# A change to a kernel

A Trainium2 kernel in raw Bass. Each change is traced through the code before it is run; then its result is given, and at the end why.

## The inputs

From the reference program:

~~~python
D_MODEL = 1024
BATCH = 1
SEQ = 512
DEPTH = 1
D_MIX = D_MODEL
D_GROUP = D_MIX // 4
HEAD_DIM = 64
N_HEADS = D_GROUP // HEAD_DIM
Q_BLOCK = 128
RWKV_LORA = 32
CONV_WIDTH = 4
LRU_C = 8.0
RMS_EPS = 1e-6
GN_EPS = 64e-5
N_RWKV_SHIFT = 3 * D_GROUP + 2 * RWKV_LORA
N_IN = 14 * D_GROUP + N_HEADS + 2 * RWKV_LORA
DEPTH_2 = 2
GRID_W = 64
CTX_LEN = 256
N_MIXERS = 4
GROUP_W = D_MODEL // N_MIXERS
MIX_W = N_MIXERS * GROUP_W
N_FOURIER = GROUP_W // HEAD_DIM
N_DIFF = GROUP_W // HEAD_DIM
DIFF_QK = HEAD_DIM // 2
DIFF_V = HEAD_DIM
N_NA = GROUP_W // HEAD_DIM
NA_KH_MAX = 8
NA_KW = 16
N_GMLP = GROUP_W // HEAD_DIM
CHUNK = 128
D_FF = 2816
CONV_W = 3
ROPE_BASE = 10000.0
EPS = 1e-6
IN_W = GROUP_W + 3 * GROUP_W + 3 * GROUP_W + 2 * GROUP_W
_drawn_inputs = setup_inputs
def setup_inputs(seed=0):
    out = dict(first_inputs(seed))
    for name, value in second_inputs(seed + 1).items():
        if name != "x":
            out[name + "_2"] = value
    return out
def setup_inputs(seed=0):
    import zlib
    import numpy as np
    out = dict(_drawn_inputs(seed))
    spreads = {}
    factors = {'rwkv_w2': 8.0,
     'rwkv_a0': 4.527,
     'rwkv_a2': 4.866,
     'rwkv_k_k': 4.205,
     'rwkv_k_a': 3.335,
     'rwkv_ln_g': 4.309,
     'rwkv_ln_b': 8.0,
     'lru_b_a': 8.0,
     'lru_b_x': 8.0,
     'g_mix_2': 8.0,
     'g_ffn_2': 6.663,
     'diff_qn_2': 8.0,
     'diff_kn_2': 8.0,
     'diff_lam_2': 8.0,
     'diff_subln_2': 64.0,
     'na_qn_2': 8.0,
     'na_kn_2': 8.0,
     'na_rpb_2': 64.0,
     'gmlp_norm_2': 8.0,
     'gmlp_b_2': 8.0,
     'ffn_conv_b_2': 7.089}
    for name, (base, spread) in spreads.items():
        noise = np.random.default_rng([zlib.crc32(name.encode()), seed]).standard_normal(out[name].shape)
        drawn = base * np.exp(spread * noise) if base else spread * noise
        out[name] = jnp.asarray(drawn.astype(out[name].dtype))
    for name, factor in factors.items():
        out[name] = (out[name] * factor).astype(out[name].dtype)
    return out
~~~

## The kernel

This version passes the check below. Parts that the changes do not touch are left out, as marked.

~~~python
from contextlib import ExitStack
import numpy as np
import concourse.bass as bass
from concourse import mybir
F32 = mybir.dt.float32
F32R = mybir.dt.float32r
ALU = mybir.AluOpType
ACT = mybir.ActivationFunctionType
AX = mybir.AxisListType.X
ds = bass.ds
P = 128
D = 1024
KD = D // P
S = 512
C = 256
NT = S // P
# ... lines 17 to 31 left out
DECAY = float(np.exp(-0.5))
HALF = DECAY * CH / 2
FQ, FK, SQ, SK, RR, RK, RV, MISC, LX, GATE = 0, 2, 4, 6, 8, 10, 12, 14, 15, 17
N1F, N1T = 25, 4
ORDER = (LX, LX + 1, MISC, RK, RK + 1, RR, RR + 1, RV, RV + 1, GATE + 6, GATE + 7, FQ, FQ + 1,
# ... lines 37 to 43 stand in the diff
    pairs = 0
    def unit(j):
        if j < len(ORDER):
            stream.append(("unit", N1T + j))
    for j in range(N_STEADY):
        unit(j + 1)
    unit(N_STEADY + 1)
    for g in range(2):
        for r in range(PER_GROUP):
            unit(N_STEADY + g * PER_GROUP + r + 2)
# ... lines 54 to 72 left out
for _table, _entries in (
        (CONST, (("ident", P), ("ones", P), ("block32", P), ("block64", P), ("rope_swap", P),
# ... lines 75 to 106 left out
        self.sem = ctx.enter_context(nc.semaphore(name))
        self.n = 0
        self.base = 0
    def up(self, instruction, by=1):
        instruction.then_inc(self.sem, by)
        self.n += by
        return self.n
def start_phase(K):
    for s in K.signals.values():
        s.base = s.n
# ... lines 117 to 138 left out
    K.met.n = goal
    start_phase(K)
def arena(K, ctx, name, shape, dtype=F32):
# ... lines 142 to 150 left out
def keep_warm(K, pe, bank, n):
    for _ in range(n):
        pe.matmul(bank[:, :], const(K, "ones"), K.cst[:, 0:S], start=True, stop=True)
def const(K, name, rows=slice(0, P)):
    if name in CONST:
        a, b = CONST[name]
        return K.cst[rows, a:b]
    a, b = CONST_FIRST[name]
    return K.cst_first[rows, a:b]
def rounded(K, name, n=0):
    at = (("ident", "causal_add", "head_row").index(name) + n) * P
    return K.cst_round[:, at:at + P]
def prm(K, name, col=0, n=1, rows=slice(0, P)):
    a = PRM[name][0] + col
    return K.prm[rows, a:a + n]
def row(K, name, first=0, n=G):
    a = ROW[name][0] + first
    return K.rows_first[:, a:a + n] if a < ROWS_FIRST else K.rows[:, a - ROWS_FIRST:a - ROWS_FIRST + n]
def stream_weights(K, n_units):
    @K.block.sync
    def _(sp):
        for j in range(RING):
            if j == 1:
                for n in range(4):
                    sp.wait_ge(K.x_slice[n].sem, 16)
                sp.wait_ge(K.signals["loaded"].sem, 32)
# ... lines 177 to 185 left out
def first_norm(K, src, dst, t, rstd, gain):
# ... lines 187 to 197 left out
        rstd_ready.up(act.activation(rstd, rstd, ACT.Exp, scale=-0.5))
# ... lines 199 to 204 left out
    def _(pe):
        pe.wait_ge(K.signals["loaded"].sem, K.signals["loaded"].n)
# ... lines 207 to 209 left out
    def _(dve):
# ... lines 211 to 216 left out
        dve.wait_ge(K.signals["loaded"].sem, K.signals["loaded"].n)
# ... lines 218 to 227 left out
def finish_norm(K, src, dst, parts, t, rstd, extra=None, warm=0, free=None):
# ... lines 229 to 275 left out
def split_moving(K, src, dst, w, units=range(KD)):
# ... lines 277 to 298 left out
def split_high(K, act, i, j, guard=True):
# ... lines 300 to 322 left out
        split_high(K, act, 0, 0, guard=False)
# ... lines 324 to 328 left out
def used_units(K, count, more, others=0):
# ... lines 330 to 357 left out
def unit_part(K, pe, q, j, moving, s, pace=None, order=range(KD), between=None):
# ... lines 359 to 364 left out
        mm = three_products(pe, K.ps[bank][:, 0:b - a], weights(K, q, k), tuple(m[:, k, a:b] for m in moving),
                            n == 0, n == KD - 1)
    return mm
def opening_part(K, pe, q, j, moving, s, part, pace=None):
# ... lines 369 to 374 left out
        mm = pe.matmul(K.ps[bank][:, 0:b - a], high, moving[part][:, k, a:b], start=(k == 0 and part == 0),
                       stop=(k == KD - 1 and part == 1), skip_group_check=True)
# ... lines 377 to 389 left out
def project(K, count, with_ctx, evac_main, evac_ctx, moving, waits=None, paired=False, gather=None, beside=None,
            ctx_units=KD, order=range(KD), between=None):
    main_free, ctx_free, lat_done = (K.signals[n] for n in ("main_free", "ctx_free", "lat_done"))
    square, gathered, added = (K.signals[n] for n in ("square", "gathered", "added"))
# ... lines 394 to 397 left out
    def _(pe):
        def unit(i, j):
# ... lines 400 to 409 left out
            if not opening:
                pe.wait_ge(main_free.sem, i * RING + (j + main_free.base + 1 - RING))
# ... lines 412 to 422 left out
    def _(dve):
        def add(n):
            entries = range(len(gather)) if n <= KD - 3 else [i for i in range(len(gather)) if gather[i][5]]
            for i in entries:
# ... lines 427 to 430 left out
                elif n >= 2 and i == entries[0]:
                    dve.wait_ge(gathered.sem, gathered.base + min(n - 1, KD - 3))
# ... lines 433 to 437 left out
        def unit(i, j):
# ... lines 439 to 447 left out
            evac_main(dve, i * RING + j, K.ps[j]).then_inc(main_free.sem, 1)
# ... lines 449 to 457 left out
    def _(act):
        def take_squares(n):
            if n == KD - 1:
                act.wait_ge(added.sem, added.base + closed)
            elif n >= 3:
                act.wait_ge(gathered.sem, gathered.base + n - 2)
# ... lines 464 to 482 left out
def softmax_attention(K, items, neg_lam=None, beside=None, dve_beside=None, act_beside=None,
# ... lines 484 to 486 left out
    scored, max_ready, exped, weighted, turned_up, turned_out, mixed, put = (K.signals[n] for n in (
# ... lines 488 to 491 left out
    with ExitStack() as ctx:
# ... lines 493 to 509 left out
        def _(pe):
# ... lines 511 to 531 left out
            def turn(t):
                if t == n_items - 1:
                    pe.wait_ge(exped.sem, exped.base + n_items * n_comp - 1)
                    keep_warm(K, pe, K.ps[score_bank(t - 1)], 2)
                if n_comp == 2:
                    pe.wait_ge(weighted.sem, weighted.base + t + 1)
                else:
                    pe.wait_ge(exped.sem, exped.base + t + 1)
                if t >= turn_banks:
                    pe.wait_ge(turned_out.sem, turned_out.base + t - turn_banks + 1)
                for b in range(items[t]["kw"] // P):
                    mm = pe.transpose(turn_tile(t, b * P, b * P + P),
                                      probs[:, t % depth, 0, b * P:b * P + P], const(K, "ident"))
                turned_up.up(mm)
            def mix(t):
                if t == n_items - 1:
                    keep_warm(K, pe, K.ps[score_bank(t - 1)], 1)
                pe.wait_ge(turned_out.sem, turned_out.base + t + 1)
# ... lines 550 to 612 left out
        def _(act):
            def exponentials(t):
                kw = items[t]["kw"]
                if t >= depth:
                    act.wait_ge(turned_up.sem, turned_up.base + t - depth + 1)
# ... lines 618 to 621 left out
            def copy_turned(t):
                act.wait_ge(turned_up.sem, turned_up.base + t + 1)
# ... lines 624 to 639 left out
def to_feature_major(K, y, tiles, put):
    turned_up, put_done = K.signals["turned_up"], K.signals["put"]
# ... lines 642 to 648 left out
    def _(dve):
        for u in range(2):
            dve.wait_ge(turned_up.sem, turned_up.base + u + 1)
# ... lines 652 to 656 left out
def forgetting_attention(K, p, v, recurrent, small):
    turn, turned, normalise, normal_act = finish_recurrence(K, p, recurrent, small)
# ... lines 659 to 679 left out
    softmax_attention(K, items, None, pe_beside, dve_beside, normal_act, end=False)
    start_phase(K)
def finish_recurrence(K, p, recurrent, small):
# ... lines 683 to 693 left out
    centred, squared, normal, y_done, y_turned, lam_ready, lam_exped = (K.signals[n] for n in (
        "centred", "y_squared", "normal", "y_done", "bank_up", "lam_ready", "lam_exped"))
    def turn(pe, t):
        if t in (10, 11):
            u = t - 10
            if u == 0:
                pe.wait_ge(y_done.sem, y_done.base + 1)
            for m in range(NT):
                mm = pe.transpose(K.ps[2 + u][:, m * P:m * P + P], y[:, m, u * P:u * P + P], const(K, "ident"))
            y_turned.up(mm)
# ... lines 704 to 708 left out
    def normalise(dve, t):
# ... lines 710 to 716 left out
        elif t == 4:
            dve.wait_ge(normal.sem, normal.base + 1)
# ... lines 719 to 741 left out
        elif t == 14:
            dve.wait_ge(lam_exped.sem, lam_exped.base + 1)
# ... lines 744 to 749 left out
    def normal_act(act, t):
        if t == 1:
            act.wait_ge(centred.sem, centred.base + 1)
            squared.up(act.activation(sqh, yh, ACT.Square))
        elif t == 3:
            act.wait_ge(centred.sem, centred.base + 2)
            link(act, K.act_step, act.activation(stats2, stats2, ACT.Ln, bias=K.gn_eps[:, 0:1], scale=1.0 / HD))
            normal.up(act.activation(stats2, stats2, ACT.Exp, scale=-0.5))
        elif t == 11:
            act.wait_ge(lam_ready.sem, lam_ready.base + 1)
# ... lines 760 to 766 left out
def stick_breaking_attention(K, rooms, p, v, out, parts, put_forgetting):
# ... lines 768 to 772 left out
    turned_up = K.signals["turned_up"]
# ... lines 774 to 784 left out
    tri_ge, ones, ident, big = (exact[:, n, :] for n in range(4))
# ... lines 786 to 891 left out
        split_high(K, act, 0, 0, guard=False)
# ... lines 893 to 896 left out
    def _(dve):
# ... lines 898 to 923 left out
        def low(n):
            k = TILE_ORDER[n]
            dve.wait_ge(high_ready.sem, high_ready.base + n + 1)
            low_ready.up(dve.tensor_tensor(parts[1][:, k, :], p[:, GATE + k, PAD:], parts[0][:, k, :].bitcast(F32),
                                           ALU.subtract))
        for to, name in ((tri_ge, "tri_ge"), (ones, "ones"), (ident, "ident"), (big, "stick_big")):
            dve.tensor_copy(to, const(K, name))
        for n in range(len(steps) + 2):
# ... lines 932 to 937 left out
            if n == 1:
                for u in range(2):
                    dve.wait_ge(turned_up.sem, turned_up.base + u + 1)
# ... lines 941 to 955 left out
def recur_and_project(K, pairs, p, v, h, scratch, small):
    sig = K.signals
    main_free, fill_free, tile_done, tile_out = (sig[n] for n in ("main_free", "fill_free", "tile_done", "tile_out"))
    lru_conv, lru_gated, lru_taken, lru_rate, lru_done = (sig[n] for n in (
# ... lines 960 to 966 stand in the diff
    x_ready, m_up, m_out, t_up, t_out = ([sig[f"{n}{b}"] for b in range(2)] for n in (
        "x_ready", "m_up", "m_out", "t_up", "t_out"))
    nd, cl, rate, kk, t0, t1, t2 = pairs
    shifted, low = K.mods_by_row[:, 0], K.mods_by_row[:, 1]
    y = nd[:, :, :].rearrange("p i s -> p (i s)").rearrange("p (c f) -> p c f", c=NT)
# ... lines 972 to 982 left out
    r, k, vv = col(RR), col(RK), col(RV)
    tok = [x[:, :, :].rearrange("p i s -> p (i s)").rearrange("p (c f) -> p c f", c=NT) for x in (t0, t1, t2, cl)]
# ... lines 985 to 1005 left out
    def taken_by(eng, j):
        if j < DVE_TAKES:
            eng.wait_ge(main_free.sem, main_free.base + j + 1)
        else:
            eng.wait_ge(fill_free.sem, fill_free.base + j - DVE_TAKES + 1)
    def bank_of(j):
        return K.ps[6 - j % 2 if j < N_STEADY else (6, 6, 5, 5, 0, 1)[(j - N_STEADY) % PER_GROUP]]
    def first_high(act, n):
        q = UNIT_AT[n]
        act.wait_ge(K.slot_full[q % RING].sem, 16 * (q // RING + 1))
        act.wait_ge(K.unit_done.sem, K.unit_done.base + n - 1)
        act.copy(K.w_high[:, n % 2], K.ring[:, q % RING]).then_inc(K.high_split.sem, 1)
    def first_low(dve, n):
        q = UNIT_AT[n]
        dve.wait_ge(K.high_split.sem, n + 1)
        dve.wait_ge(K.unit_used.sem, q)
        dve.tensor_tensor(K.w_low[:, n % 2], K.ring[:, q % RING], K.w_high[:, n % 2].bitcast(F32),
                          ALU.subtract).then_inc(K.unit_used.sem, 1)
# ... lines 1024 to 1032 left out
    def _(pe):
        filler = [N_STEADY, 0]
        K.pairs_modulated, K.mods_summed, K.mods_copied = 0, sig["mods_summed"], sig["mods_copied"]
        def k_step(j, k):
            if k == 0:
                pe.wait_ge(K.unit_used.sem, UNIT_AT[N1T + j] + 1)
                r = (j - N_STEADY) % PER_GROUP
                if j < N_STEADY:
                    if j >= 2:
                        taken_by(pe, j - 2)
                elif r == 4:
                    pe.wait_ge(w_out.sem, w_out.base + 2 * ((j - N_STEADY) // PER_GROUP) + 2)
                elif j == N_STEADY:
                    taken_by(pe, j - 1)
                elif r in (1, 3):
                    taken_by(pe, j - 1)
            mm = three_products(pe, bank_of(j)[:, :], weights(K, N1T + j, k), tuple(m[:, k, :] for m in h),
# ... lines 1050 to 1058 left out
        for j in range(N1T):
            pe.wait_ge(K.unit_used.sem, j + 1)
            for m in range(NT):
                for kk_ in range(2):
                    kt, c = 2 * j + kk_, slice(kk_ * S, kk_ * S + S)
                    if m == 0:
                        pe.wait_ge(norm_low.sem, norm_low.base + kt + 1)
                    mm = three_products(pe, K.ps[m][:, :], tuple(x[:, kt, m * P:m * P + P] for x in h),
                                        (K.w_high[:, j % 2, c], K.w_low[:, j % 2, c]), kt == 0, kt == KD - 1)
                if m == NT - 1:
# ... lines 1069 to 1077 stand in the diff
                for i in range(2):
                    pe.wait_ge(lru_conv.sem, lru_conv.base + i + 1)
                    pe.matmul(K.ps[2 * i][:, :], lru_w[:, i], xc[:, i], start=True, stop=True)
                    lru_gated.up(pe.matmul(K.ps[2 * i + 1][:, :], lru_w[:, 2 + i], xc[:, i], start=True, stop=True))
            if j == 4:
                pe.wait_ge(low_ready.sem, low_ready.base + 2)
                pe.wait_ge(lru_taken.sem, lru_taken.base + 1)
# ... lines 1085 to 1087 left out
                    mm = pe.matmul(K.ps[i][:, :], lora[32:64, i * P:i * P + P], low[32:64, :], start=True, stop=True)
                projected.up(mm)
            if j == 6:
                pe.wait_ge(low_ready.sem, low_ready.base + 3)
                pe.wait_ge(act_out.sem, act_out.base + 1)
# ... lines 1093 to 1099 stand in the diff
                        at = c * H + i * 2
# ... lines 1101 to 1117 stand in the diff
            tc_ = slice(c * CH, c * CH + CH)
            if c == 0:
                keep_warm(K, pe, K.ps[4], 2)
                for i in range(2):
                    pe.wait_ge(turned_out[i].sem, turned_out[i].base + 4)
                taken_by(pe, N_STEADY - 2)
            if c == 2:
                taken_by(pe, N_STEADY + PER_GROUP - 1)
# ... lines 1126 to 1131 left out
            for e in range(2):
                rw = row64(e)
                for n, (l, m) in enumerate(((kk, rate), (rate, kk), (k, kk), (k, r), (rate, r))):
# ... lines 1135 to 1139 left out
        def level_m(g, lev, b):
# ... lines 1141 to 1144 left out
            if lev == 1 and b == 0:
                taken_by(pe, N_STEADY + g * PER_GROUP + 1)
            for hd, (e, i) in enumerate(heads):
# ... lines 1148 to 1207 left out
        for g in range(NT // 2):
# ... lines 1209 to 1225 left out
            fill(2)
            modulation_pairs(K, pe, 1)
            apply(2 * g + 1)
            fill(2)
            advance(2 * g)
# ... lines 1231 to 1236 stand in the diff
                    n = g * STEPS + lev - 1
                    pool.wait_ge(taken.sem, taken.base + 2 * g + b + 1)
                    if n:
                        pool.wait_ge(m_up[b].sem, m_up[b].base + n)
                    mask = const(K, "level")[:, lev * HD:lev * HD + HD]
# ... lines 1242 to 1245 left out
    def _(dve):
# ... lines 1247 to 1254 left out
        def convolve(i):
# ... lines 1256 to 1262 left out
            lru_conv.up(ins)
        def gate_lru():
            for i in range(2):
                dve.wait_ge(lru_rate.sem, lru_rate.base + 1 + i)
                dve.tensor_tensor(lg[:, i], lg[:, i], xc[:, i], ALU.mult)
                ins = dve.scalar_tensor_tensor(th[:, i], lr[:, i], 1.0, th[:, i], ALU.add, ALU.mult)
            link(dve, K.dve_step, ins)
            lru_done.up(dve.tensor_scalar(th, th, 0.0, None, ALU.max))
        def scan_lru():
            dve.wait_ge(lru_rate.sem, lru_rate.base + 4)
# ... lines 1273 to 1278 stand in the diff
            if j in (0, 1):
                if j == 0:
                    dve.wait_ge(sig["padded"].sem, sig["padded"].n)
# ... lines 1282 to 1288 stand in the diff
                dve.wait_ge(mixed.sem, mixed.n)
                for i in range(2):
                    ins = dve.tensor_scalar(kk[:, i], k[:, i], prm(K, "k_k", i), None, ALU.mult)
                kk_out.up(ins)
            if j == 5:
                gate_lru()
            if j == 6:
# ... lines 1296 to 1306 stand in the diff
                link(dve, K.dve_step, ins)
                link(dve, K.dve_step, dve.tensor_tensor(k, k, t0[:, :, :], ALU.mult))
                for i in range(2):
                    dve.scalar_tensor_tensor(rkr[:, i], r[:, i], prm(K, "r_k", i), k[:, i], ALU.mult, ALU.mult)
                dve.wait_ge(normed.sem, normed.base + 1)
                for i in range(2):
                    ins = dve.tensor_scalar(t0[:, i], K.ps[4 - 2 * i][:, :], 1e-12, None, ALU.max)
                kk_out.up(ins)
            if j == 8:
                scan_lru()
            if j == 3:
# ... lines 1318 to 1323 stand in the diff
            if j == 9:
                dve.wait_ge(bonus_up.sem, bonus_up.base + 1)
                dve.tensor_copy(bonus, K.ps[4][:, 0:NT * H].rearrange("p (c h) -> p c h", c=NT))
# ... lines 1327 to 1336 stand in the diff
                    turned_out[0].up(dve.tensor_copy(tok[n // 2][:, :, 0:P],
                                                     K.ps[n % 4][:, :].rearrange("p (c f) -> p c f", c=NT)))
# ... lines 1339 to 1345 stand in the diff
        def take_products(c):
            g, b = divmod(c, 2)
            dve.wait_ge(produced.sem, produced.base + c + 1)
            if g:
                dve.wait_ge(x_ready[b].sem, x_ready[b].base + g * (STEPS - 1))
# ... lines 1351 to 1357 left out
            for e in range(2):
                dve.tensor_copy(a_mat[b][halves[1], 1, e], prod(0, e)[halves[1], :, halves[0]])
                for rows in halves:
                    mask = const(K, "level0_t")[rows].unsqueeze(1).to_broadcast([HD, 2, HD])
                    ins = dve.tensor_tensor(t_two[b][rows, 0, e], prod(1, e)[rows, :, rows], mask, ALU.mult)
            dve.wait_ge(taken.sem, taken.base + c + 1)
            ins = dve.tensor_tensor(both(t_two[b][:, 1]), both(a_mat[b][:, 0]), four(const(K, "level")[:, 0:HD]), ALU.mult)
            link(dve, K.dve_step, ins)
            for which in range(2):
                dve.tensor_tensor(both(t_two[b][:, which]), both(t_two[b][:, which]), four(const(K, "ident_half")), ALU.add)
            if g == 0:
                dve.memset(t_t[b][halves[1], :, :, 0:HD], 0.0)
            for e in range(2):
                dve.tensor_tensor(ak_t[b][:, e], prod(2, e), wide(const(K, "strict_t")), ALU.mult)
                dve.tensor_tensor(rk_t[b][:, e], prod(3, e), wide(const(K, "incl_t")), ALU.mult)
                ins = dve.tensor_tensor(rb_t[b][:, e], prod(4, e), wide(const(K, "incl_t")), ALU.mult)
# ... lines 1374 to 1409 left out
            y_out.up(ins)
        def split_next(j):
            if j + 2 < len(ORDER):
                first_low(dve, N1T + j + 2)
# ... lines 1414 to 1420 stand in the diff
            beside(j)
        split_next(N_STEADY - 1)
        s_out.up(dve.memset(state, 0.0))
        for g in range(NT // 2):
            first = N_STEADY + g * PER_GROUP
# ... lines 1426 to 1442 left out
    def _(act):
# ... lines 1444 to 1456 left out
        def lru_gates():
            act.wait_ge(lru_gated.sem, lru_gated.base + 2)
# ... lines 1459 to 1462 left out
            lru_taken.up(act.activation(lr[:, 0], lr[:, 0], ACT.Identity, scale=s8[:, 0:1]))
            link(act, K.act_step, act.activation(lr[:, 1], lr[:, 1], ACT.Identity, scale=s8[:, 1:2]))
        def lru_rates():
            for i in range(2):
                act.activation(la[:, i], lr[:, i], ACT.Exp)
                link(act, K.act_step, act.activation(th[:, i], lr[:, i], ACT.Tanh, scale=-1.0))
                lru_rate.up(act.activation(lr[:, i], lr[:, i], ACT.Exp, scale=2.0))
        def lru_roots():
            act.wait_ge(lru_done.sem, lru_done.base + 1)
            for i in range(2):
                lru_rate.up(act.activation(th[:, i], th[:, i], ACT.Sqrt))
        def decay_gates():
            act.wait_ge(projected.sem, projected.base + 1)
            for i in range(2):
                act.activation(nd[:, i], K.ps[2 + i][:, :], ACT.Sigmoid, bias=prm(K, "w0", i))
                ins = act.activation(rate[:, i], K.ps[i][:, :], ACT.Sigmoid, bias=prm(K, "a0", i))
            act_out.up(ins)
        def square_kk():
# ... lines 1481 to 1492 stand in the diff
        def beside(j):
            if j == 0:
                lru_softplus()
                sig["conditioned"].up(act.activation(K.cond[:, :, MOD_ROWS - 2:MOD_ROWS],
                                                     prm(K, "c", 0, 2 * KD).rearrange("p (s k) -> p k s", s=2), ACT.Silu))
            elif j == 2:
                low_rank()
            elif j == 3:
                lru_gates()
            elif j == 4:
                lru_rates()
            elif j == 5:
                square_kk()
                decay_gates()
            elif j == 6:
                lru_roots()
            elif j == 7:
                exp_and_log(act)
                act.wait_ge(fox_gate.sem, fox_gate.base + 1)
                for func, scale, bias in ((ACT.Abs, 1.0, 0.0), (ACT.Exp, -1.0, 0.0)):
                    link(act, K.act_step, act.activation(gate_abs, gate_abs, func, scale=scale))
                fox_soft.up(act.activation(gate_abs, gate_abs, ACT.Ln, bias=K.one[gate_rows, 0:1]))
                decays()
            elif j == 9:
                act.wait_ge(fox_gate.sem, fox_gate.base + 2)
                fox_soft.up(act.copy(K.fox_gate[:, :], p[:, MISC, PAD:]))
                act.wait_ge(K.loaded_rest.sem, K.loaded_rest.n)
                act.copy(K.cst_round[:, 0:P], const(K, "ident"))
                act.copy(K.cst_round[:, P:2 * P], const(K, "causal_add"))
                act.copy(K.cst_round[:, 2 * P:].rearrange("p (h n) -> p h n", h=H),
                         const(K, "head_row").unsqueeze(2).to_broadcast([P, H, P]))
            elif j in (10, 11):
                for n in (1, 3) if j == 10 else (5, 7):
                    act.wait_ge(turned_up.sem, turned_up.base + n + 1)
                    turned_out[1].up(act.copy(tok[n // 2][:, :, P:2 * P],
                                              K.ps[n % 4][:, :].rearrange("p (c f) -> p c f", c=NT)))
        def finish(j):
            act.wait_ge(K.unit_done.sem, done(j))
            to, bank = p[:, ORDER[j], PAD:PAD + S], bank_of(j)[:, :]
            if ORDER[j] >= GATE:
                fill_free.up(act.activation(to, bank, ACT.Silu))
            elif ORDER[j] in (FQ, FQ + 1):
                fill_free.up(act.activation(to, bank, ACT.Identity, scale=HD ** -0.5))
            else:
                fill_free.up(act.copy(to, bank))
        def split_next(j):
            if j + 2 < len(ORDER):
                first_high(act, N1T + j + 2)
        for n in range(2, N1T + 1):
            first_high(act, n)
        for m in range(NT):
            if m == NT - 1:
                act.wait_ge(K.unit_done.sem, done(-1))
# ... lines 1546 to 1556 stand in the diff
            for j in (first, first + 1):
                finish(j)
                split_next(j)
            for lev in range(1, LEVELS):
                n = g * STEPS + lev - 1
# ... lines 1562 to 1567 left out
                if lev == 4:
                    finish(first + 2)
                    split_next(first + 2)
            for j in (first + 3, first + 4, first + 5):
                finish(j)
                split_next(j)
    K.unit = K.unit_used.n = FIRST_ENTRIES
    K.high_split.n = N1T + len(ORDER)
    K.unit_done.n += N1T + len(ORDER)
    meet(K)
    return y, kk, v_tok, bonus
def modulation_pairs(K, pe, n):
    for _ in range(min(n, MOD_PAIRS - K.pairs_modulated)):
# ... lines 1581 to 1585 left out
        which = int(g >= MOD_PASS[0])
# ... lines 1587 to 1590 left out
        for u in range(2):
            pe.wait_ge(K.slot_full[(q + u) % RING].sem, 16 * ((q + u) // RING + 1))
            for kk in range(2):
# ... lines 1594 to 1608 left out
        mm = pe.matmul(K.ps[6][:, j * MOD_ROWS:(j + 1) * MOD_ROWS], K.mods_by_row[:, which, j * P:j * P + P],
                       const(K, "fold"), start=True, stop=True)
# ... lines 1611 to 1642 left out
def modulated_norm(K, layer, which, with_ctx, h, t, rstd, sums, gain=None, eps=None, extra=None, warm=0, free=None):
# ... lines 1644 to 1690 left out
def token_projections(K, layer, ctx_out, p, v, uv, moving, rope, swapped_sin, sq, rs, parts):
    tile_done, tile_out, ctx_tile_out, done = (K.signals[n] for n in ("tile_done", "tile_out", "ctx_tile_out", "normed"))
    swapped, roped, rope_loaded = (K.signals[n] for n in ("swapped", "roped", "loaded_tables"))
    first, base = K.unit, K.unit_done.base
# ... lines 1695 to 1699 left out
    main_free, ctx_free, uv_out = (K.signals[n] for n in ("main_free", "ctx_free", "uv_out"))
# ... lines 1701 to 1707 left out
    def _(pe):
        step = 0
        for b, tiles in enumerate(counts):
            for j in range(4):
                q = first + 4 * b + j
                pe.wait_ge(K.unit_used.sem, q + 1)
                for m in range(tiles):
                    if b == j == 0 and m < NT:
                        pe.wait_ge(main_free.sem, main_free.n - NT + m + 1)
                    if b == j == 0 and m >= NT:
                        pe.wait_ge(ctx_free.sem, ctx_free.n - ctx_units + m - NT + 1)
                    if b and j == 0:
                        pe.wait_ge(tile_out.sem, tile_out.base + min(m + 1, NT))
                        if m >= NT:
                            pe.wait_ge(ctx_tile_out.sem, ctx_tile_out.base + m - NT + 1)
# ... lines 1723 to 1735 left out
                    if step >= rope_first and (step - rope_first) % 4 == 0 and r < 4:
                        if r == 0:
                            pe.wait_ge(done.sem, done.base + len(jobs))
                        if r >= 2:
                            pe.wait_ge(roped.sem, roped.base + r - 1)
# ... lines 1741 to 1744 left out
    def _(dve):
        step = 0
        dve.wait_ge(main_free.sem, main_free.n)
        dve.wait_ge(ctx_free.sem, ctx_free.n)
        for b, tiles in enumerate(counts):
            for j in range(4):
                for m in range(tiles):
# ... lines 1752 to 1758 left out
                    if step >= rope_first and (step - rope_first) % 4 == 0 and r < 4:
# ... lines 1760 to 1762 left out
                        dve.wait_ge(swapped.sem, swapped.base + r + 1)
# ... lines 1764 to 1777 left out
    def _(act):
        step, tile_count = 0, 0
        for b, tiles in enumerate(counts):
            for j in range(4):
                split_high(K, act, 0, 4 * b + j + 1)
                for m in range(tiles):
# ... lines 1784 to 1787 left out
                    if step >= rope_first + 1 and (step - rope_first - 1) % 4 == 0 and r < 4:
                        x, high = to_split(r)
                        act.wait_ge(roped.sem, roped.base + r + 1)
# ... lines 1791 to 1825 left out
def differential_attention(K, layer, ctx_out, p, v, y, h_parts, sq, rs):
# ... lines 1827 to 1908 left out
    def dve_beside(dve, t):
# ... lines 1910 to 1924 left out
        if t + 1 in job_at:
            n = job_at[t + 1]
            u, c0, _ = jobs[n]
            dve.wait_ge(bank_free.sem, bank_free.base + pieces.index((u - NK, int(c0 == S))) + 1)
# ... lines 1929 to 1951 left out
def neighbourhood_attention(K, layer, ctx_out, p, v, uv, y, y2, z, odd, bias, dft, ws, squares, stats, y_parts):
# ... lines 1953 to 2026 left out
    def dve_beside(dve, t):
# ... lines 2028 to 2049 left out
        if t - 1 in split_at:
            dve.wait_ge(high_ready.sem, high_ready.base + OUT_ORDER.index(split_at[t - 1]) + 1)
# ... lines 2052 to 2095 left out
    softmax_attention(K, items, None, pe_beside, dve_beside, act_beside, slots=4, follows=K.signals["normed"], end=False)
    start_phase(K)
    turned_up, turned_out, put = (K.signals[n] for n in ("turned_up", "turned_out", "put"))
# ... lines 2099 to 2111 left out
    def _(dve):
        for u in range(2):
            dve.wait_ge(turned_up.sem, turned_up.base + u + 1)
# ... lines 2115 to 2118 left out
        if ctx_out:
            dve.wait_ge(turned_up.sem, turned_up.base + 3)
# ... lines 2121 to 2126 left out
    def _(act):
        for n in (6, 7):
            act.wait_ge(turned_out.sem, turned_out.base + n - 5)
# ... lines 2130 to 2135 left out
def feed_forward(K, layer, with_ctx, sums, out, c_rows=None):
# ... lines 2137 to 2143 left out
    with ExitStack() as ctx:
# ... lines 2145 to 2177 left out
        put, ctx_put, high_ready, low_ready, out_done, ctx_out_done = (K.signals[n] for n in (
# ... lines 2179 to 2292 left out
        K.entries, K.loop_first = None, 0
# ... lines 2294 to 2300 left out
        square, gathered, added = (K.signals[n] for n in ("square", "gathered", "added"))
# ... lines 2302 to 2346 left out
        def _(act):
# ... lines 2348 to 2353 left out
            def squares(n):
                if n == KD - 1:
                    act.wait_ge(added.sem, added.base + 2)
                elif n >= 3:
                    act.wait_ge(gathered.sem, gathered.base + n - 2)
# ... lines 2359 to 2381 left out
        def _(dve):
# ... lines 2383 to 2402 left out
            def take(a, o):
                n = 4 * a + o
                wait_out(a, o, out_done, 4 if with_ctx else 3)
                put.up(dve.scalar_tensor_tensor(K.xT[:, n, 0:S], K.ps[o if with_ctx else 4 * (1 - a) + o][:, :],
                                                K.mods[:, layer, 5 * KD + n, 0:1], K.xT[:, n, 0:S], ALU.mult, ALU.add))
            def take_ctx(a, o):
                n = 4 * a + o
                wait_out(a, o, ctx_out_done, 3)
# ... lines 2411 to 2413 left out
            def add(n, s):
                c0, w = ((0, S), (S, C))[s]
                dve.wait_ge(square.sem, square.base + 2 * n + s + 1)
                if n >= 2:
                    dve.wait_ge(gathered.sem, gathered.base + n - 1)
# ... lines 2419 to 2450 left out
        K.entries = None
        if gather:
            start_phase(K)
            return [(K.sums[:, c0:c0 + w], added.n - 1 + s,
                     last_squares(K, lambda n, c0=c0, w=w: sq[:, n, c0:c0 + w], s, 2)) for s, (c0, w) in enumerate(spans)]
# ... lines 2456 to 2461 left out
            sp.wait_ge(stored.sem, stored.n)
SIGNALS = ("met", "act_step", "dve_step", "conv_step", "unit_used", "loaded_late", "unit_done", "high_split",
           "high_ready", "low_ready", "square", "added", "stat", "rstd", "normed", "main_free", "ctx_free",
           "scored", "max_ready", "exped", "weighted", "turned_up", "turned_out", "mixed", "put",
# ... lines 2466 to 2472 stand in the diff
def build(nc, dram):
    with ExitStack() as ctx:
        K = Kit()
        K.nc, K.serial, K.unit, K.entries, K.loop_first = nc, 0, 0, None, 0
        K.signals = {n: Signal(nc, ctx, n) for n in SIGNALS}
        K.met, K.unit_used, K.loaded_late = (K.signals[n] for n in ("met", "unit_used", "loaded_late"))
        K.unit_done, K.high_split = K.signals["unit_done"], K.signals["high_split"]
        K.act_step, K.dve_step, K.conv_step = (K.signals[n] for n in ("act_step", "dve_step", "conv_step"))
        K.slot_full = [Signal(nc, ctx, f"slot_full{j}") for j in range(RING)]
        K.na_values = nc.dram_tensor("na_values", (S, G), F32).ap()
        K.x_apart = nc.dram_tensor("x_apart", (P, KD, S + C), F32).ap()
        K.silu_rows = nc.dram_tensor("silu_rows", (P, 2 * D), F32).ap()
        K.head_parts = nc.dram_tensor("head_parts", (2, 2, 2, P, S + C), F32).ap()
        K.w_units, K.lru_w_dram, K.lora_dram = dram["w_units"], dram["lru_w"], dram["lora"]
        sb = lambda name, shape: ctx.enter_context(nc.sbuf_tensor(name, shape, F32))
        K.psum = ctx.enter_context(nc.psum_tensor("psum", [P, 8 * S], F32))
        K.ps = [K.psum[:, j * S:(j + 1) * S] for j in range(8)]
        K.ring = sb("ring", [P, RING, KD * P])
        with ExitStack() as overlaid:
            K.stacked = arena(K, overlaid, "stacked_heads", [P, 2, 2, 2, S + C], F32R)
        K.xT = sb("xT", [P, KD, S + C])
        K.w_high, K.w_low = arena_pair(K, ctx, "unit", [P, 2, KD * P])
        K.cst = sb("constants", [P, width(CONST)])
        K.prm = sb("parameters", [P, NPRM])
        K.rows = sb("row_parameters", [P, NROW - ROWS_FIRST])
        K.sums = sb("sums", [P, S + C])
        K.final = sb("final", [P, 2, KD])
        K.x_slice = [K.signals[f"x_slice{n}"] for n in range(4)]
        K.mods = sb("mods", [P, 2, 6 * KD, 2])
        K.gains = sb("gains", [P, 2, 2, 2, KD])
        scal = sb("scalars", [P, 8])
        K.eps, K.gn_eps, K.one, K.half, K.minus_half, K.eps_squared = (scal[:, j:j + 1] for j in range(6))
        K.neg_lam = scal[:, 6:8]
        first = ctx.enter_context(ExitStack())
        K.cst_first = arena(K, first, "constants_first", [P, width(CONST_FIRST)])
        K.rows_first = arena(K, first, "row_parameters_first", [P, ROWS_FIRST])
        K.cst_round = arena(K, first, "constants_rounded", [P, (2 + H) * P], F32R)
        K.fox_gate = arena(K, first, "forget_gate_parts", [P, S], F32R)
        K.cond = arena(K, first, "cond", [P, KD, 2 * MOD_ROWS - 2])
        K.mods_by_row = arena(K, first, "mods_by_row", [P, 2, S])
        K.block = ctx.enter_context(nc.Block())
        loaded, K.loaded_rest = K.signals["loaded"], K.signals["loaded_rest"]
# ... lines 2515 to 2530 left out
        K.unit_done.n = 1
        meet(K)
        @K.block.gpsimd
        def _(pool):
            for n in range(4):
                pool.wait_ge(K.x_slice[n].sem, 16)
            pool.wait_ge(loaded.sem, loaded.n)
# ... lines 2538 to 2545 left out
def first_block(K, dram):
    with ExitStack() as ctx:
# ... lines 2548 to 2567 left out
        x_again, main_free, added = (K.signals[n] for n in ("x_again", "main_free", "added"))
# ... lines 2569 to 2577 left out
        def _(dve):
            dve.wait_ge(x_again.sem, x_again.n)
        @K.block.scalar
        def _(act):
            act.wait_ge(x_again.sem, x_again.n)
# ... lines 2583 to 2590 left out
        project(K, KD, False, add_to_x, None, parts, (pace,), gather=gather, order=TILE_ORDER,
                beside=lambda dve, n: finish_modulation(K, dve) if n == 0 else None)
# ... lines 2593 to 2608 left out
def mixers(K, layer, ctx_out, dram, sums, plain):
    late, tables = K.loaded_late, K.signals["loaded_tables"]
    with ExitStack() as ctx:
# ... lines 2612 to 2621 left out
        with ExitStack() as rope_room:
# ... lines 2623 to 2635 left out
            def finish_x(dve, n):
                if n == 0:
                    dve.wait_ge(K.signals["extra_rstd"].sem, K.signals["extra_rstd"].n)
# ... lines 2639 to 2644 left out
            project(K, 4, True, *feature(DK), h, waits, paired=True, beside=finish_x if ctx_out else None,
                    ctx_units=4 if ctx_out else 2)
            parts = arena(K, rope_room, "head_parts_high", [P, 4, S + C], F32R)
            main_free = K.signals["main_free"]
            @K.block.gpsimd
            def _(pool):
                pool.wait_ge(main_free.sem, main_free.n)
# ... lines 2652 to 2664 left out
        def _(pool):
            tile_out = K.signals["tile_out"]
            pool.wait_ge(tile_out.sem, tile_out.n)
# ... lines 2668 to 2712 left out
        main_free, ctx_free, added = (K.signals[n] for n in ("main_free", "ctx_free", "added"))
# ... lines 2714 to 2721 left out
        project(K, KD, ctx_out, lat, cnt, h, (pace, None), gather=gather, order=OUT_ORDER,
                between=turn_output)
# ... lines 2724 to 2787 left out
    blocks.update(rr=cols(w1, rw, g), rk=cols(w1, rw + g, g), rv=cols(w1, rw + 2 * g, g))
# ... lines 2789 to 2813 left out
        up = a["ffn_up_2"][l].reshape(D, 2, KF, P).transpose(0, 2, 1, 3).reshape(D, 2 * FF)
# ... lines 2815 to 2882 left out
~~~

## The check

Each version is built for the chip and then run in the instruction-level simulator with its race detector on. The run must end, and the outputs must be finite and agree with the reference within bounds. A version can fail by a data race, a semaphore race, a deadlock, NaN or inf, wrong values, a read of memory that it has not written, or a refusal by the build. The simulator fills memory that was never written with NaN and refuses most reads of bytes that still belong to an earlier tile.

## Change 1, to the kernel above

~~~diff
--- before.py
+++ after.py
@@ -37,7 +37,7 @@
          FK, FK + 1, SQ, SQ + 1, SK, SK + 1, *range(GATE, GATE + 6))
 N_STEADY = 13
 PER_GROUP = (len(ORDER) - N_STEADY) // 2
-DVE_TAKES = 9
+DVE_TAKES = 8
 PAIRS_BEHIND = (0, 1, 2, 1, 0, 0)
 def first_stream():
     stream = [("unit", n) for n in range(N1T + 1)]
@@ -960,7 +960,7 @@
         "lru_conv", "lru_gated", "lru_taken", "lru_rate", "lru_done"))
     mixed, low_ready, projected, act_out, kk_out, normed = (sig[n] for n in (
         "prepared", "soft", "scored", "exped", "weighted", "summed"))
-    fox_gate, fox_soft, bonus_up = sig["fox_gate"], sig["fox_soft"], sig["bonus_up"]
+    fox_gate, fox_soft, bonus_up, scaled_up = sig["fox_gate"], sig["fox_soft"], sig["bonus_up"], sig["scaled_up"]
     rwkv_ready, turned_up, turned_out = sig["rwkv_ready"], sig["turned_up"], (sig["turned_out"], sig["put"])
     produced, taken, w_up, w_out, u_up, u_out, y_up, y_out, s_out = (
         sig[n] for n in ("produced", "taken", "w_up", "w_out", "u_up", "u_out", "y_up", "y_out", "s_out"))
@@ -1069,9 +1069,26 @@
                     mm.then_inc(K.unit_done.sem, 1)
                 elif j == N1T - 1:
                     tile_done.up(mm)
+        def turn(q, x):
+            for i in range(2):
+                if q >= 2:
+                    pe.wait_ge(turned_out[i].sem, turned_out[i].base + q - 1)
+                for c in range(NT):
+                    mm = pe.transpose(K.ps[(2 * q + i) % 4][:, c * P:c * P + P], x[:, i, c * P:c * P + P],
+                                      const(K, "ident"))
+                turned_up.up(mm)
         for j in range(N_STEADY):
             for kt in range(KD):
                 k_step(j, kt)
+                if j == N_STEADY - 1 and kt == 3:
+                    pe.wait_ge(rwkv_ready.sem, rwkv_ready.base + 1)
+                    pe.wait_ge(scaled_up.sem, scaled_up.base + 2)
+                    turn(0, kk)
+                    turn(1, rate)
+                if j == N_STEADY - 1 and kt == 5:
+                    turn(2, k)
+                if j == N_STEADY - 1 and kt == 6:
+                    turn(3, vv)
             if j == 2:
                 pe.wait_ge(K.loaded_late.sem, K.loaded_late.n)
                 pe.wait_ge(tile_out.sem, tile_out.base + NT)
@@ -1093,7 +1110,7 @@
                 for i in range(2):
                     mm = pe.matmul(K.ps[4 - 2 * i][:, :], const(K, "block64"), t1[:, i], start=True, stop=True)
                 normed.up(mm)
-            if j == 8:
+            if j == 9:
                 pe.wait_ge(kk_out.sem, kk_out.base + 3)
                 for c in range(NT):
                     for i in range(2):
@@ -1101,17 +1118,6 @@
                         mm = pe.matmul(K.ps[4][:, at:at + 2], rkr[:, i, c * CH:c * CH + CH], const(K, "head_pair"),
                                        start=True, stop=True)
                 bonus_up.up(mm)
-                keep_warm(K, pe, K.ps[1], 2)
-            if j == 10:
-                pe.wait_ge(rwkv_ready.sem, rwkv_ready.base + 1)
-                for q, x in enumerate((kk, rate, k, vv)):
-                    for i in range(2):
-                        if q >= 2:
-                            pe.wait_ge(turned_out[i].sem, turned_out[i].base + q - 1)
-                        for c in range(NT):
-                            mm = pe.transpose(K.ps[(2 * q + i) % 4][:, c * P:c * P + P], x[:, i, c * P:c * P + P],
-                                              const(K, "ident"))
-                        turned_up.up(mm)
             if j == 3:
                 pe.wait_ge(sig["conditioned"].sem, 1)
         def produce(c):
@@ -1231,6 +1237,10 @@
             advance(2 * g + 1)
     @K.block.gpsimd
     def _(pool):
+        pool.wait_ge(kk_out.sem, kk_out.base + 3)
+        pool.wait_ge(act_out.sem, act_out.base + 2)
+        scaled_up.up(pool.tensor_tensor(k, k, t2[:, :, :], ALU.mult))
+        scaled_up.up(pool.tensor_tensor(r, r, t1[:, :, :], ALU.mult))
         for g in range(NT // 2):
             for lev in range(1, STEPS):
                 for b in range(2):
@@ -1273,6 +1283,7 @@
             for i in range(2):
                 ins = dve.tensor_tensor(lg[:, i], lg[:, i], th[:, i], ALU.mult)
             link(dve, K.dve_step, ins)
+            first_low(dve, N1T + 10)
             for i in range(2):
                 dve.tensor_tensor_scan(p[:, LX + i, PAD:], la[:, i], lg[:, i], 0.0, ALU.mult, ALU.add)
         def beside(j):
@@ -1282,7 +1293,7 @@
                 dve.wait_ge(main_free.sem, main_free.base + j + 1)
                 convolve(j)
             elif ORDER[j] in MU_COLUMN:
-                dve.wait_ge(main_free.sem, main_free.base + j + 1)
+                taken_by(dve, j)
                 mix(ORDER[j])
             if j == 4:
                 dve.tensor_scalar(one_less, prm(K, "k_a", 0, 2), -1.0, 1.0, ALU.mult, ALU.add)
@@ -1296,11 +1307,13 @@
                 dve.wait_ge(K.loaded_rest.sem, K.loaded_rest.n)
                 dve.wait_ge(act_out.sem, act_out.base + 1)
                 link(dve, K.dve_step, dve.tensor_scalar(nd[:, :, :], nd[:, :, :], -DECAY, None, ALU.mult))
+                first_low(dve, N1T + 8)
                 for i in range(2):
                     ins = dve.tensor_tensor_scan(cl[:, i], const(K, "chunk_keep"), nd[:, i], 0.0, ALU.mult, ALU.add)
                 link(dve, K.dve_step, ins)
                 kk_out.up(dve.tensor_tensor(nd[:, :, :], cl[:, :, :], nd[:, :, :], ALU.subtract))
             if j == 7:
+                first_low(dve, N1T + 9)
                 for i in range(2):
                     ins = dve.tensor_scalar(t0[:, i], rate[:, i], prm(K, "k_a", i), one_less[:, i:i + 1],
                                             ALU.mult, ALU.add)
@@ -1318,6 +1331,7 @@
                 link(dve, K.dve_step, dve.tensor_scalar(gate, gate, prm(K, "b_f", rows=gate_rows), None, ALU.add))
                 fox_gate.up(dve.tensor_scalar(gate_abs, gate, -1.0, None, ALU.mult))
             if j == 8:
+                first_low(dve, N1T + 11)
                 dve.wait_ge(fox_soft.sem, fox_soft.base + 1)
                 link(dve, K.dve_step, dve.tensor_scalar(gate_min, gate, 0.0, -1.0, ALU.min, ALU.mult))
                 fox_gate.up(dve.tensor_tensor_scan(gate, gate_min, gate_abs, 0.0, ALU.add, ALU.add))
@@ -1327,10 +1341,9 @@
                 dve.wait_ge(act_out.sem, act_out.base + 2)
                 link(dve, K.dve_step, dve.tensor_tensor(kk[:, :, :], kk[:, :, :], t0[:, :, :], ALU.mult))
                 link(dve, K.dve_step, dve.tensor_tensor(rate[:, :, :], rate[:, :, :], kk[:, :, :], ALU.mult))
+                first_low(dve, N1T + 12)
                 dve.tensor_tensor(rate[:, :, :], rate[:, :, :], t2[:, :, :], ALU.mult)
-                dve.scalar_tensor_tensor(kk[:, :, :], kk[:, :, :], -1.0, nd[:, :, :], ALU.mult, ALU.mult)
-                dve.tensor_tensor(k, k, t2[:, :, :], ALU.mult)
-                rwkv_ready.up(dve.tensor_tensor(r, r, t1[:, :, :], ALU.mult))
+                rwkv_ready.up(dve.scalar_tensor_tensor(kk[:, :, :], kk[:, :, :], -1.0, nd[:, :, :], ALU.mult, ALU.mult))
             if j in (10, 11):
                 for n in (0, 2) if j == 10 else (4, 6):
                     dve.wait_ge(turned_up.sem, turned_up.base + n + 1)
@@ -1339,7 +1352,7 @@
             if j == 12:
                 dve.wait_ge(fox_soft.sem, fox_soft.base + 2)
                 dve.tensor_tensor(K.fox_gate[96:P, :], p[96:P, MISC, PAD:], K.fox_gate[96:P, :].bitcast(F32), ALU.subtract)
-                taken_by(dve, DVE_TAKES + 1)
+                taken_by(dve, ORDER.index(GATE + 7))
                 for i in range(2):
                     lru_gate = p[:, GATE + 6 + i, PAD:]
                     dve.tensor_tensor(lru_gate, p[:, LX + i, PAD:], lru_gate, ALU.mult)
@@ -1414,7 +1427,8 @@
         for n in range(2, N1T + 1):
             first_low(dve, n)
         for j in range(N_STEADY):
-            first_low(dve, N1T + j + 1)
+            if j < 7 or j == N_STEADY - 1:
+                first_low(dve, N1T + j + 1)
             if j < DVE_TAKES:
                 dve.wait_ge(K.unit_done.sem, done(j))
                 main_free.up(dve.tensor_copy(p[:, ORDER[j], PAD:PAD + S], bank_of(j)[:, :]))
@@ -1481,12 +1495,15 @@
             act.wait_ge(kk_out.sem, kk_out.base + 1)
             low_ready.up(act.activation(t1[:, :, :], kk[:, :, :], ACT.Square))
         def decays():
+            first_high(act, N1T + 9)
             act.wait_ge(kk_out.sem, kk_out.base + 2)
             act.wait_ge(normed.sem, normed.base + 1)
             act.activation(t1[:, :, :], cl[:, :, :], ACT.Exp, bias=K.half[:, 0:1])
             act.activation(t2[:, :, :], cl[:, :, :], ACT.Exp, bias=K.minus_half[:, 0:1], scale=-1.0)
             act.activation(decay_end, cl[:, :, CH - 1::CH], ACT.Exp)
             act.activation(nd[:, :, :], nd[:, :, :], ACT.Exp, bias=K.half[:, 0:1])
+            first_high(act, N1T + 10)
+            finish(8)
             act.wait_ge(kk_out.sem, kk_out.base + 3)
             link(act, K.act_step, act.activation(t0[:, :, :], t0[:, :, :], ACT.Ln))
             act_out.up(act.activation(t0[:, :, :], t0[:, :, :], ACT.Exp, scale=-0.5))
@@ -1546,11 +1563,19 @@
             else:
                 act.wait_ge(tile_done.sem, tile_done.base + m + 1)
             tile_out.up(act.copy(v[:, m, :], K.ps[m][:, :]))
-        for j in range(N_STEADY):
+        for j in range(8):
             first_high(act, N1T + j + 1)
-            if j >= DVE_TAKES:
-                finish(j)
             beside(j)
+        first_high(act, N1T + 11)
+        finish(9)
+        first_high(act, N1T + 12)
+        beside(9)
+        finish(10)
+        first_high(act, N1T + 13)
+        finish(11)
+        beside(10)
+        beside(11)
+        finish(12)
         split_next(N_STEADY - 1)
         for g in range(NT // 2):
             first = N_STEADY + g * PER_GROUP
@@ -2466,7 +2491,7 @@
            "ctx_put", "prepared", "soft", "summed", "produced", "taken", "x_ready0", "x_ready1",
            "m_up0", "m_up1", "m_out0", "m_out1", "t_up0", "t_up1", "t_out0", "t_out1", "w_up",
            "w_out", "u_up", "u_out", "y_up", "y_out", "s_out", "tile_done", "conv", "silu",
-           "conditioned", "lru_conv", "lru_gated", "lru_taken", "lru_rate", "lru_done", "rwkv_ready", "fill_free", "fox_gate", "fox_soft", "centred", "normal", "y_done", "lam_ready", "lam_exped", "mod_turned", "mod_copied", "bonus_up", "x_again", "gathered", "extra_rstd", "out_done", "ctx_out_done", "x_slice0", "x_slice1", "x_slice2", "x_slice3", "pair_done", "loaded", "padded", "tile_out", "ctx_tile_out", "swapped", "roped",
+           "conditioned", "lru_conv", "lru_gated", "lru_taken", "lru_rate", "lru_done", "rwkv_ready", "fill_free", "fox_gate", "fox_soft", "centred", "normal", "y_done", "lam_ready", "lam_exped", "mod_turned", "mod_copied", "bonus_up", "scaled_up", "x_again", "gathered", "extra_rstd", "out_done", "ctx_out_done", "x_slice0", "x_slice1", "x_slice2", "x_slice3", "pair_done", "loaded", "padded", "tile_out", "ctx_tile_out", "swapped", "roped",
            "moved", "lat_done", "bank_up", "bank_free", "lambda_ready", "y_squared", "y_summed", "y_rstd", "uv_squared", "uv_summed",
            "uv_rstd", "z_ready", "total_read", "uv_out", "mods_summed", "mods_copied", "rows_in", "rows_out", "rows_ready", "head_high", "head_low", "parts_out0", "parts_out1", "stacked0", "stacked1", "x_put", "x_back", "loaded_tables", "loaded_rest", "stored", "stick_high", "stick_low")
 N_UNITS = N1F + N1T + KD + 2 * MOD_UNITS + 2 * (N2F + 8 + KD + 44 + 22)
~~~

### Trace

1. The hunks in diff order.
 - `DVE_TAKES` 9→8: `taken_by`, `main_free`, `fill_free`.
 - New name `scaled_up`.
 - PE: `turn(q, x)` moves from after j=10 into j=12, at kt 3, 5 and 6 (banks 0-3). The bonus moves from j=8 to j=9 (bank 4), and a `keep_warm` on bank 1 goes.
 - Pool: waits `kk_out`+3 and `act_out`+2, then does `k*t2` and `r*t1`.
 - DVE: `first_low` of N1T+8 to N1T+12 is placed inside `beside`. `mix` uses `taken_by`. `rwkv_ready` moves to the `kk` product. The j=12 index is rewritten, and the loop guard is `j < 7 or j == N_STEADY - 1`.
 - ACT: `first_high` 9, 10 and `finish(8)` go inside `decays`. The loop is unrolled after j=7.
 - `SIGNALS` gains `scaled_up`.

2. Who evacuates unit 8? `ORDER[8]` is RV+1. DVE copies j=0..7, so `main_free` reaches base+8. ACT finishes 8 in `decays`, then 9, 10, 11, 12 and the group units. `fill_free` at base+j-8+1 therefore names unit j: 8→1, 9→2, 12→5. The order is ascending, so each count names the right unit. `finish(8)` takes the `act.copy` branch, since RV+1 is neither a gate nor FQ. The mix of column 8 waits `taken_by(dve, j)`, which is `fill_free` base+1. At j=12 the index is `ORDER.index(GATE + 7)`=10, giving base+3, which covers units 9 and 10. The old `DVE_TAKES + 1` was also 10.

3. Is each weight split made once and in order? Offsets are relative to N1T. ACT issues 1..8 in the loop j=0..7, then 9 and 10 in `decays`, 11, 12, 13 in the tail, and 14 in `split_next`. DVE issues 1..7 for j=0..6, 8 in beside(6), 9 in beside(7), 10 in `scan_lru` at j=8, 11 at the later `if j == 8`, 12 at j=9, 13 at j=12, then 14. Both are complete and ascending, so `high_split` ≥ n+1 and `unit_used` ≥ q keep their meaning. Slot reuse: `first_high` n waits `unit_done` base+n-1, which is the completion of unit n-2, the previous owner of slot n%2. `first_low` n follows that through `high_split`.

4. Does the new interleave deadlock? Walk it from j=6.
 - DVE beside(6) needs `act_out`+1 (ACT beside(5)) and `first_high` 8, which ACT issues after `lru_roots`. That waits `lru_done`, given by DVE at j=5.
 - PE unit 7 needs low 7 (DVE j=6, loop top). Unit 8 needs low 8 and `main_free` 7.
 - ACT beside(7): `fox_gate`+1 comes from j=3, then high 9 waits done(7). DVE at j=7 copies unit 7, then low 9 waits high 9. PE unit 7 waits on neither.
 - ACT `decays` then waits `kk_out`+2 (DVE j=6) and `normed`+1 (PE after unit 6). High 10 and `finish(8)` wait done(8), whose needs are already met. ACT then waits `kk_out`+3, issued at DVE j=7, which needs low 9 and `normed` only. No cycle.

5. Continue from DVE j=8.
 - The mix needs `finish(8)`, which stands before ACT's wait on `kk_out`+3. `lru_rate`+4 comes from ACT beside(6), and low 10 needs high 10. Low 11 needs high 11, which follows `act_out`+2 and done(9). PE unit 9 needs low 9 and `main_free` 8, both given by DVE j=7. `fox_soft`+1 was issued before `decays`; DVE then issues `fox_gate`+2.
 - DVE j=9 needs `bonus_up`: PE after unit 9, given `kk_out`+3. Low 12 needs high 12, which waits done(10): PE unit 10 needs low 10 and `fill_free` 1. Then `rwkv_ready`.
 - PE unit 11 needs low 11 and `fill_free` 2, `finish(9)`. Unit 12 needs low 12 and `fill_free` 3, `finish(10)`, which follows ACT beside(9) and its `fox_gate`+2. All are met.

6. The turns inside unit 12. PE waits `rwkv_ready` and `scaled_up`+2 after kt=3. `turn(0)` and `turn(1)` fill banks 0,1,2,3 and raise `turned_up` to 4. DVE j=10 needs counts 1 and 3; ACT beside(10) needs 2 and 4. ACT arrives there after high 13 and `finish(11)`, both satisfied by done(11). `turn(2)` waits `turned_out` base+1 per side before banks 0 and 1; `turn(3)` waits base+2 before banks 2 and 3. DVE j=11 reads counts 5 and 7, ACT 6 and 8. `finish(12)` comes after beside(11), and nothing in the turns waits for it. High 13 precedes beside(10), so low 13 at DVE j=12 is fed.

7. Do the transposes damage the open sum of unit 12? `bank_of(12)` is `K.ps[6]`; the transposes touch banks 0-3. The Trainium skill's PSUM page says a first matmul clears bits only in its own bank and quadrants, so bank 6 keeps its partial sum. Unit 12 uses weight slot (N1T+12)%2; high 14, of the same parity, waits done(12). `ident` is only read.

8. Pool products. Inputs are SBUF fp32 views with the shapes DVE used before, so there is no PSUM operand. The writer of `t1` and `t2` is ACT in `decays`, before the instruction that raises `act_out` to +2. The last write of `k` and the `rkr` reads of `k` and `r` stand on DVE before the instruction raising `kk_out` to +3; VectorE is strict FIFO by the skill. `square_kk` reads `kk`, not `k`. At j=9 DVE no longer touches `k` or `r`; it reads `t2`, as Pool does, so both only read.
 Could `t1` or `t2` be overwritten under Pool? `tok` aliases t0, t1, t2 and `cl`. Its writes wait `turned_up`, which PE raises only after `scaled_up`+2. The two Pool operations each add one, so +2 requires both. `turn(2, k)` and `produce` follow that wait on PE.

9. Does `rwkv_ready` still cover `kk`, `rate` and `vv`? It is on the last DVE instruction, after `rate*t2`. Linked steps precede both read-modify-writes; the inserted `first_low` falls after the link. The `vv` mixes at j=7 and j=8 are earlier in DVE's queue. `nd` is final by `act_out`+2.

10. The bonus. Bank 4's earlier norm values are read by the DVE operation that raises `kk_out` to +3, which PE waits for. DVE copies the bonus at j=9 before `rwkv_ready`; the later `keep_warm` on `K.ps[4]` in `produce` is after PE's wait on it. `head_pair` loading precedes `kk_out` by the `loaded_rest` wait at DVE j=6. The removed `keep_warm` carried no wait.

11. Semaphores. `scaled_up` is in `SIGNALS`, with Pool its sole incrementer. `kk_out` and `act_out` gain one waiter with a ≥ test and keep single incrementers. `meet` and the group lines 1426-1442 are left out; nothing printed there contradicts the new counts. Group waits through `taken_by` shift consistently with `DVE_TAKES`.

12. Weighing. The riskiest new access is Pool's in-place write of `k` and `r`, closed before by `kk_out`+3 and after by `pe.wait_ge(scaled_up.sem, scaled_up.base + 2)`. The riskiest order is DVE low 12 ahead of `rwkv_ready`, closed because unit 10 needs only low 10 and `finish(8)`. No fault was found; the forecast is a pass, with the left-out lines as the remaining doubt.

Verdict before the run: it passes the check (chance of passing: 87 in 100).

### Result

The version passed the check. It also gave the right result on a Trainium2 chip.

## Why change 1 passed

A near version failed with a data race:

~~~text
RaceCondition: Single-core race (core 0)
WRITE(rwkv_t1_17) without proper synchronization with prior op READ(rwkv_t1_17) which is Pool instruction #20, but this WRITE is only synchronized with Pool instructions through #15.
Prior Instruction I-1983 :  PL TensorTensor out=[dt.float32@p_10_set+4132:[[12900, 128], [516, 2], [1, 512]]] in=[dt.float32@p_10_set+4132:[[12900, 128], [516, 2], [1, 512]], dt.float32@rwkv_t1_17_set:[[1024, 128], [1, 1024]]] op=AluOpType.mult  update:S[scaled_up]++1
[cut]
~~~

From that version to this one:

~~~diff
--- before.py
+++ after.py
@@ -1083,8 +1083,8 @@
                 if j == N_STEADY - 1 and kt == 3:
                     pe.wait_ge(rwkv_ready.sem, rwkv_ready.base + 1)
+                    pe.wait_ge(scaled_up.sem, scaled_up.base + 2)
                     turn(0, kk)
                     turn(1, rate)
                 if j == N_STEADY - 1 and kt == 5:
-                    pe.wait_ge(scaled_up.sem, scaled_up.base + 2)
                     turn(2, k)
                 if j == N_STEADY - 1 and kt == 6:
~~~

The most fragile place is `t1`. Pool reads it in `pool.tensor_tensor(r, r, t1[:, :, :], ALU.mult)`, while `tok` lists `t1` second, so the copies for n=2 (DVE) and n=3 (ACT) overwrite it. Those copies wait only on `turned_up`, at base+3 and base+4, which `turn(1, rate)` raises. `rwkv_ready` now sits on a DVE instruction and says nothing about Pool. The order is therefore carried by `pe.wait_ge(scaled_up.sem, scaled_up.base + 2)` standing ahead of `turn(0, kk)`: no `turned_up` increment of these turns can precede both Pool products.

In the near version the same wait stood just before `turn(2, k)`. That still guarded `k`, and `t2` (n=4, 5), but `turned_up` reached 4 first. The message names the prior read, I-1983, Pool reading `rwkv_t1_17` and incrementing `scaled_up`, and a write synchronized with Pool only through #15 when #20 was needed. The writer is cut off; likely it is the DVE or ACT copy into `tok[1]`.

The deciding rule, that a write needs synchronization with the earlier read on another engine, comes from the message; the aliasing comes from the code. Before the change DVE made the `r` product itself, under `rwkv_ready`. The passing version also ran right on the chip; the near version on a chip is not run.

The trace in hindsight. The forecast was right. Step 8 decided it: it asked whether `t1` or `t2` could be overwritten under Pool, and closed that with `turned_up` being raised only after `scaled_up`+2, exactly the order the near version lacked.

Step 10 is false in "Bank 4's earlier norm values are read by the DVE operation that raises `kk_out` to +3". In `K.ps[4 - 2 * i]` the raising operation is i=1 and reads bank 2; bank 4 is read by i=0, one instruction ahead in the same queue, so the conclusion stands.

Step 11 left `meet` and the left-out group lines open; the pass settles that doubt for the simulator, and the chip run gave the right result.

To carry over. When a product moves from one engine to Pool, list every buffer it reads as well as those it writes, find later tiles aliased onto them, and place the wait on Pool ahead of the first signal that releases a writer of any of them.
